# GLA chunk-state matmuls: PSUM placement of the three chunk products, their completion semaphore and the state recurrence that reads them

A Trainium2 kernel in raw Bass, reviewed for correctness before it was run.

## The reference

~~~python
import jax, jax.numpy as jnp
from jax import lax
import numpy as np
D_MODEL = 4096
BATCH = 1
SEQ = 256
DEPTH = 2
MIX_WIDTH = D_MODEL
BRANCH = MIX_WIDTH // 4
S5_GROUP = 16
S5_GROUPS = BRANCH // S5_GROUP
S5_STATE = 64
S5_DT_MIN = 1e-3
S5_DT_MAX = 1e-1
MLA_NOPE = 128
MLA_ROPE = 64
MLA_V = 128
MLA_HEADS = BRANCH // MLA_V
MLA_Q_RANK = D_MODEL * 3 // 16
MLA_KV_RANK = D_MODEL // 8
ROPE_THETA = 10000.0
Q_BLOCK = 128
NEG_INF = -1e30
GLA_HEADS = 4
GLA_DV = BRANCH // GLA_HEADS
GLA_DK = GLA_DV // 2
GLA_GATE_RANK = 16
GLA_TAU = 16.0
GLA_CHUNK = 64
LRU_BLOCKS = 8
LRU_BLOCK_W = BRANCH // LRU_BLOCKS
LRU_CONV = 4
LRU_C = 8.0
NORM_EPS = 1e-6
IN_SIZES = (BRANCH, BRANCH,
            MLA_Q_RANK, MLA_KV_RANK, MLA_ROPE, BRANCH,
            GLA_HEADS * GLA_DK, GLA_HEADS * GLA_DK, BRANCH,
            GLA_GATE_RANK, BRANCH,
            BRANCH, BRANCH)
IN_COLS = 7 * BRANCH + MLA_Q_RANK + MLA_KV_RANK + MLA_ROPE + 2 * GLA_HEADS * GLA_DK + GLA_GATE_RANK
kernel_name = "hybrid_s5_mla_gla_rglru_parallel_heads"
def rms_norm(x, g):
    x32 = x.astype(jnp.float32)
    y = x32 * lax.rsqrt(jnp.mean(x32 * x32, axis=-1, keepdims=True) + NORM_EPS)
    return (y * g.astype(jnp.float32)).astype(x.dtype)
def split_cols(z):
    idx = np.cumsum(IN_SIZES)[:-1].tolist()
    return jnp.split(z, idx, axis=-1)
def linear_scan(a, b):
    def combine(left, right):
        a_l, b_l = left
        a_r, b_r = right
        return a_l * a_r, a_r * b_l + b_r
    _, h = lax.associative_scan(combine, (a, b), axis=1)
    return h
def s5_mixer(u, lam_re, lam_im, b_re, b_im, c_re, c_im, d, log_dt, w_glu, b_glu):
    bsz, seq, _ = u.shape
    f32 = jnp.float32
    lam = lax.complex(lam_re.astype(f32), lam_im.astype(f32))
    dt = jnp.exp(log_dt.astype(f32))[:, None]
    lam_bar = jnp.exp(lam * dt)
    b_c = lax.complex(b_re.astype(f32), b_im.astype(f32))
    b_bar = ((lam_bar - 1.0) / lam)[..., None] * b_c
    c_c = lax.complex(c_re.astype(f32), c_im.astype(f32))
    ug = u.astype(f32).reshape(bsz, seq, S5_GROUPS, S5_GROUP)
    bu = jnp.einsum('blgh,gph->blgp', ug.astype(jnp.complex64), b_bar)
    state = linear_scan(jnp.broadcast_to(lam_bar, bu.shape), bu)
    y = jnp.einsum('blgp,ghp->blgh', state, c_c).real + d.astype(f32) * ug
    y = jax.nn.gelu(y.reshape(bsz, seq, BRANCH))
    y = y * jax.nn.sigmoid(y @ w_glu.astype(f32) + b_glu.astype(f32))
    return y.astype(u.dtype)
def rope(x, positions):
    half = MLA_ROPE // 2
    inv_freq = 1.0 / (ROPE_THETA ** (jnp.arange(half, dtype=jnp.float32) / half))
    ang = positions.astype(jnp.float32)[..., None] * inv_freq
    cos = jnp.cos(ang)[:, :, None, :]
    sin = jnp.sin(ang)[:, :, None, :]
    x32 = x.astype(jnp.float32)
    x1, x2 = x32[..., :half], x32[..., half:]
    return jnp.concatenate([x1 * cos - x2 * sin, x2 * cos + x1 * sin], axis=-1).astype(x.dtype)
def mla_mixer(c_q, c_kv, k_rope, positions, q_norm_g, kv_norm_g, w_uq, w_uk, w_uv):
    bsz, seq, _ = c_q.shape
    dqk = MLA_NOPE + MLA_ROPE
    q = (rms_norm(c_q, q_norm_g) @ w_uq).reshape(bsz, seq, MLA_HEADS, dqk)
    q = jnp.concatenate([q[..., :MLA_NOPE], rope(q[..., MLA_NOPE:], positions)], axis=-1)
    c = rms_norm(c_kv, kv_norm_g)
    k_nope = (c @ w_uk).reshape(bsz, seq, MLA_HEADS, MLA_NOPE)
    v = (c @ w_uv).reshape(bsz, seq, MLA_HEADS, MLA_V)
    k_r = rope(k_rope[:, :, None, :], positions)
    k = jnp.concatenate([k_nope, jnp.broadcast_to(k_r, (bsz, seq, MLA_HEADS, MLA_ROPE))], axis=-1)
    scale = dqk ** -0.5
    n_blk = seq // Q_BLOCK
    q_blocks = q.reshape(bsz, n_blk, Q_BLOCK, MLA_HEADS, dqk).transpose(1, 0, 2, 3, 4)
    key_idx = jnp.arange(seq)
    def attend(args):
        q_blk, blk = args
        s = jnp.einsum('bqhd,bkhd->bhqk', q_blk, k).astype(jnp.float32) * scale
        q_idx = blk * Q_BLOCK + jnp.arange(Q_BLOCK)
        s = jnp.where(key_idx[None, :] <= q_idx[:, None], s, NEG_INF)
        p = jax.nn.softmax(s, axis=-1).astype(v.dtype)
        return jnp.einsum('bhqk,bkhd->bqhd', p, v)
    o = lax.map(attend, (q_blocks, jnp.arange(n_blk)))
    return o.transpose(1, 0, 2, 3, 4).reshape(bsz, seq, MLA_HEADS * MLA_V)
def gla_mixer(q, k, v, g_lr, w_g2, b_g, out_g):
    bsz, seq, _ = q.shape
    n_ch = seq // GLA_CHUNK
    f32 = jnp.float32
    def chunks(t, dim):
        return t.astype(f32).reshape(bsz, n_ch, GLA_CHUNK, GLA_HEADS, dim).transpose(0, 3, 1, 2, 4)
    log_a = jax.nn.log_sigmoid(g_lr.astype(f32) @ w_g2.astype(f32) + b_g.astype(f32)) / GLA_TAU
    qc = chunks(q, GLA_DK) * GLA_DK ** -0.5
    kc = chunks(k, GLA_DK)
    vc = chunks(v, GLA_DV)
    cum = jnp.cumsum(chunks(log_a, GLA_DK), axis=3)
    q_dec = qc * jnp.exp(cum)
    k_inv = kc * jnp.exp(-cum)
    causal = jnp.tril(jnp.ones((GLA_CHUNK, GLA_CHUNK), dtype=bool))
    att = jnp.where(causal, jnp.einsum('bhncd,bhnsd->bhncs', q_dec, k_inv), 0.0)
    o = jnp.einsum('bhncs,bhnsv->bhncv', att, vc)
    total = cum[:, :, :, -1:, :]
    kv = jnp.einsum('bhncd,bhncv->bhndv', kc * jnp.exp(total - cum), vc)
    decay = jnp.exp(total[:, :, :, 0, :])
    def step(s, inp):
        dec, kv_n = inp
        return dec[..., None] * s + kv_n, s
    s0 = jnp.zeros((bsz, GLA_HEADS, GLA_DK, GLA_DV), f32)
    _, s_prev = lax.scan(step, s0, (jnp.moveaxis(decay, 2, 0), jnp.moveaxis(kv, 2, 0)))
    o = o + jnp.einsum('bhncd,bhndv->bhncv', q_dec, jnp.moveaxis(s_prev, 0, 2))
    o = o.transpose(0, 2, 3, 1, 4).reshape(bsz, seq, GLA_HEADS, GLA_DV)
    o = rms_norm(o, out_g.reshape(GLA_HEADS, GLA_DV))
    return o.reshape(bsz, seq, BRANCH).astype(q.dtype)
def rglru_mixer(x, conv_w, conv_b, w_a, b_a, w_x, b_x, lam):
    bsz, seq, _ = x.shape
    f32 = jnp.float32
    xc = lax.conv_general_dilated(
        x, conv_w.reshape(LRU_CONV, 1, BRANCH).astype(x.dtype), window_strides=(1,),
        padding=((LRU_CONV - 1, 0),), dimension_numbers=('NWC', 'WIO', 'NWC'),
        feature_group_count=BRANCH) + conv_b
    xb = xc.astype(f32).reshape(bsz, seq, LRU_BLOCKS, LRU_BLOCK_W)
    r = jax.nn.sigmoid(jnp.einsum('blhi,hij->blhj', xb, w_a.astype(f32))
                       + b_a.astype(f32).reshape(LRU_BLOCKS, LRU_BLOCK_W))
    i = jax.nn.sigmoid(jnp.einsum('blhi,hij->blhj', xb, w_x.astype(f32))
                       + b_x.astype(f32).reshape(LRU_BLOCKS, LRU_BLOCK_W))
    log_a = -LRU_C * r * jax.nn.softplus(-lam.astype(f32).reshape(LRU_BLOCKS, LRU_BLOCK_W))
    gated = jnp.sqrt(-jnp.expm1(2.0 * log_a)) * (i * xb)
    h = linear_scan(jnp.exp(log_a), gated)
    return h.reshape(bsz, seq, BRANCH).astype(x.dtype)
def setup_inputs(seed: int = 0) -> dict:
    key = jax.random.key(seed)
    ks = iter(jax.random.split(key, 48))
    f32 = jnp.float32
    L = DEPTH
    def nrm(shape, scale):
        return jax.random.normal(next(ks), shape, f32) * scale
    def gain(shape):
        return 1.0 + nrm(shape, 0.02)
    x = nrm((BATCH, SEQ, D_MODEL), 1.0)
    offset = jax.random.randint(next(ks), (BATCH, 1), 0, 4096, dtype=jnp.int32)
    positions = offset + jnp.arange(SEQ, dtype=jnp.int32)[None, :]
    norm_g = gain((L, D_MODEL))
    w_in = nrm((L, D_MODEL, IN_COLS), D_MODEL ** -0.5)
    n_idx = jnp.arange(S5_STATE, dtype=f32)
    s5_lambda_re = -0.5 + nrm((L, S5_GROUPS, S5_STATE), 0.01)
    s5_lambda_im = jnp.pi * n_idx + nrm((L, S5_GROUPS, S5_STATE), 0.01)
    s5_b_re = nrm((L, S5_GROUPS, S5_STATE, S5_GROUP), (2 * S5_GROUP) ** -0.5)
    s5_b_im = nrm((L, S5_GROUPS, S5_STATE, S5_GROUP), (2 * S5_GROUP) ** -0.5)
    s5_c_re = nrm((L, S5_GROUPS, S5_GROUP, S5_STATE), (2 * S5_STATE) ** -0.5)
    s5_c_im = nrm((L, S5_GROUPS, S5_GROUP, S5_STATE), (2 * S5_STATE) ** -0.5)
    s5_d = nrm((L, S5_GROUPS, S5_GROUP), 1.0)
    s5_log_dt = jax.random.uniform(next(ks), (L, S5_GROUPS), f32,
                                   float(np.log(S5_DT_MIN)), float(np.log(S5_DT_MAX)))
    s5_w_glu = nrm((L, BRANCH, BRANCH), BRANCH ** -0.5)
    s5_b_glu = nrm((L, BRANCH), 0.01)
    s5_out_g = gain((L, BRANCH))
    mla_q_norm_g = gain((L, MLA_Q_RANK))
    mla_kv_norm_g = gain((L, MLA_KV_RANK))
    mla_w_uq = nrm((L, MLA_Q_RANK, MLA_HEADS * (MLA_NOPE + MLA_ROPE)), MLA_Q_RANK ** -0.5)
    mla_w_uk = nrm((L, MLA_KV_RANK, MLA_HEADS * MLA_NOPE), MLA_KV_RANK ** -0.5)
    mla_w_uv = nrm((L, MLA_KV_RANK, MLA_HEADS * MLA_V), MLA_KV_RANK ** -0.5)
    mla_out_g = gain((L, BRANCH))
    gla_w_gate = nrm((L, GLA_GATE_RANK, GLA_HEADS * GLA_DK), GLA_GATE_RANK ** -0.5)
    gla_b_gate = nrm((L, GLA_HEADS * GLA_DK), 0.1)
    gla_out_g = gain((L, BRANCH))
    lru_conv_w = nrm((L, LRU_CONV, BRANCH), LRU_CONV ** -0.5)
    lru_conv_b = nrm((L, BRANCH), 0.01)
    lru_w_a = nrm((L, LRU_BLOCKS, LRU_BLOCK_W, LRU_BLOCK_W), LRU_BLOCK_W ** -0.5)
    lru_b_a = nrm((L, BRANCH), 0.01)
    lru_w_x = nrm((L, LRU_BLOCKS, LRU_BLOCK_W, LRU_BLOCK_W), LRU_BLOCK_W ** -0.5)
    lru_b_x = nrm((L, BRANCH), 0.01)
    a0 = jax.random.uniform(next(ks), (L, BRANCH), f32, 0.9, 0.999)
    p0 = a0 ** (1.0 / LRU_C)
    lru_lambda = jnp.log(p0) - jnp.log1p(-p0)
    lru_out_g = gain((L, BRANCH))
    w_out = nrm((L, MIX_WIDTH, D_MODEL), MIX_WIDTH ** -0.5)
    final_g = gain((D_MODEL,))
    return {"x": x, "positions": positions, "norm_g": norm_g, "w_in": w_in,
            "s5_lambda_re": s5_lambda_re, "s5_lambda_im": s5_lambda_im,
            "s5_b_re": s5_b_re, "s5_b_im": s5_b_im, "s5_c_re": s5_c_re, "s5_c_im": s5_c_im,
            "s5_d": s5_d, "s5_log_dt": s5_log_dt, "s5_w_glu": s5_w_glu, "s5_b_glu": s5_b_glu,
            "s5_out_g": s5_out_g, "mla_q_norm_g": mla_q_norm_g, "mla_kv_norm_g": mla_kv_norm_g,
            "mla_w_uq": mla_w_uq, "mla_w_uk": mla_w_uk, "mla_w_uv": mla_w_uv, "mla_out_g": mla_out_g,
            "gla_w_gate": gla_w_gate, "gla_b_gate": gla_b_gate, "gla_out_g": gla_out_g,
            "lru_conv_w": lru_conv_w, "lru_conv_b": lru_conv_b, "lru_w_a": lru_w_a, "lru_b_a": lru_b_a,
            "lru_w_x": lru_w_x, "lru_b_x": lru_b_x, "lru_lambda": lru_lambda, "lru_out_g": lru_out_g,
            "w_out": w_out, "final_g": final_g}
def reference(x, positions, norm_g, w_in, s5_lambda_re, s5_lambda_im, s5_b_re, s5_b_im,
              s5_c_re, s5_c_im, s5_d, s5_log_dt, s5_w_glu, s5_b_glu, s5_out_g,
              mla_q_norm_g, mla_kv_norm_g, mla_w_uq, mla_w_uk, mla_w_uv, mla_out_g,
              gla_w_gate, gla_b_gate, gla_out_g, lru_conv_w, lru_conv_b, lru_w_a, lru_b_a,
              lru_w_x, lru_b_x, lru_lambda, lru_out_g, w_out, final_g):
    for l in range(DEPTH):
        h = rms_norm(x, norm_g[l])
        z = h @ w_in[l]
        (s5_u, s5_gate, mla_cq, mla_ckv, mla_kr, mla_gate, gla_q, gla_k, gla_v,
         gla_glr, gla_gate, lru_u, lru_gate) = split_cols(z)
        y_s5 = rms_norm(s5_mixer(s5_u, s5_lambda_re[l], s5_lambda_im[l], s5_b_re[l], s5_b_im[l],
                                 s5_c_re[l], s5_c_im[l], s5_d[l], s5_log_dt[l], s5_w_glu[l],
                                 s5_b_glu[l]), s5_out_g[l]) * jax.nn.silu(s5_gate)
        y_mla = rms_norm(mla_mixer(mla_cq, mla_ckv, mla_kr, positions, mla_q_norm_g[l],
                                   mla_kv_norm_g[l], mla_w_uq[l], mla_w_uk[l], mla_w_uv[l]),
                         mla_out_g[l]) * jax.nn.silu(mla_gate)
        y_gla = gla_mixer(gla_q, gla_k, gla_v, gla_glr, gla_w_gate[l], gla_b_gate[l],
                          gla_out_g[l]) * jax.nn.silu(gla_gate)
        y_lru = rms_norm(rglru_mixer(lru_u, lru_conv_w[l], lru_conv_b[l], lru_w_a[l], lru_b_a[l],
                                     lru_w_x[l], lru_b_x[l], lru_lambda[l]),
                         lru_out_g[l]) * jax.nn.silu(lru_gate)
        y = jnp.concatenate([y_s5, y_mla, y_gla, y_lru], axis=-1)
        x = x + y @ w_out[l]
    return rms_norm(x, final_g)
_drawn_inputs = setup_inputs
def setup_inputs(seed=0):
    import zlib
    import numpy as np
    out = dict(_drawn_inputs(seed))
    spreads = {}
    factors = {'s5_lambda_re': 8.0,
     's5_lambda_im': 2.699,
     's5_b_re': 3.827,
     's5_b_im': 3.781,
     's5_c_re': 3.872,
     's5_c_im': 3.802,
     's5_log_dt': 2.727,
     's5_b_glu': 8.0,
     's5_out_g': 7.333,
     'mla_q_norm_g': 8.0,
     'mla_kv_norm_g': 5.829,
     'mla_out_g': 7.434,
     'gla_b_gate': 3.59,
     'gla_out_g': 7.608,
     'lru_b_a': 8.0,
     'lru_b_x': 8.0,
     'lru_out_g': 7.476,
     'final_g': 2.814}
    for name, (base, spread) in spreads.items():
        noise = np.random.default_rng([zlib.crc32(name.encode()), seed]).standard_normal(out[name].shape)
        drawn = base * np.exp(spread * noise) if base else spread * noise
        out[name] = __import__('jax').numpy.asarray(drawn.astype(out[name].dtype))
    for name, factor in factors.items():
        out[name] = (out[name] * factor).astype(out[name].dtype)
    return out
~~~

## The kernel before

This version passed the check below.

Parts that the change does not touch are left out, as marked.

~~~python
import numpy as np
import concourse.bass as bass
from concourse import mybir
from contextlib import ExitStack
P = 128
L = 2
T = 256
D = 4096
KT = D // P
BR = D // 4
G8 = BR // P
QR, KVR, ROPE = D * 3 // 16, D // 8, 64
CQ, CKV = QR // P, KVR // P
CC = 256
CH_HALF = KT // 2
CH_PAIR = 2 * CH_HALF
CH_GLU = 4
N_PRE, N_MID = 0, 9 * CH_PAIR
N_GATE = N_MID + 2 * CH_PAIR + 4 * CH_GLU
N_OUT = N_GATE + G8 * CH_PAIR
N_LAYER = N_OUT + 8 * CH_PAIR
H_PRE, H_MID, H_GATE = 0, 18, 26
H_OUT = H_GATE + 2 * G8
H_LAYER = H_OUT + 16
C_LAYER = 6
MID_GLU = 3 * CH_HALF
MID_V3 = MID_GLU + 4 * CH_GLU
MID_END = MID_V3 + CH_HALF
Y_LAST = {5: 0, 8: 1, 11: 2, 14: 3, 21: 4, 22: 5}
Y_OUT = {p - 6: p for p in range(6, 16)}
RAW, W2, LOOK = 8, 4, 3
Z_S5, Z_KG, Z_YMLA, Z_QK, Z_LRU, NZ = 0, 10, 11, 12, 20, 36
Z_LATENT = (8, 9, 28, 29, 30, 31, 32, 33, 34, 35)
(C_CONV, C_CONVB, C_BA, C_BX, C_LAM, C_LRUG, C_MLAG, C_GLAG, C_GLAB, C_S5G, C_S5D) = (0, 4, 5, 6, 7, 8, 9, 10, 11,
                                                                                         12, 13)
NPG_IN = 14
C_F0, C_SR, C_NSI, C_R, C_SP2, C_HBA, C_HBX, C_NSP4, NPG = 14, 18, 22, 26, 30, 31, 32, 33, 34
K_PERM1, K_PERM2, K_ID, K_AMASK, K_GMASK, K_CMASK, K_IOTA, NK = 0, 128, 256, 384, 640, 768, 1024, 1280
S_NORM, S_QG, S_KVG, S_BGLU, S_FG, S_INVF, NS = 0, 32, 38, 42, 50, 82, 83
EPS = 1e-6
MAGIC = 12582912.0
TWO_PI = 6.283185
SCALE = float(128 + ROPE) ** -0.5
TAU = 16.0
HEAVY = 1.0e30
def trunk(nc, w, x, pos, const, small, pg_in, s5raw, mlaw_d, mixw_d, s5w_d, wg2_d, out):
    F, R, I = mybir.dt.float32, mybir.dt.float32r, mybir.dt.int32
    ACT, ALU, AX = mybir.ActivationFunctionType, mybir.AluOpType, mybir.AxisListType
    ctx = ExitStack()
    with ctx:
        def sb(name, shape, dt=F):
            return ctx.enter_context(nc.sbuf_tensor(name, shape, dt))
        def sem(name):
            return ctx.enter_context(nc.semaphore(name))
        xres = nc.dram_tensor("xres", (P, KT, T), F).ap()
# ... lines 56 to 121 left out
        ps = ctx.enter_context(nc.psum_tensor("ps", [P, 8, 512], F))
        B_BU, B_Y, B_A, B_B = 4, 5, 6, 7
        BANKS_BU = (B_BU, B_B)
# ... lines 125 to 156 left out
        qk_ready, att_ready, ket_copied, att_masked = (sem("qk_ready"), sem("att_ready"), sem("ket_copied"),
                                                       sem("att_masked"))
        kvs_ready, st_ready, og_ready, yg_ready, yg_squared = (sem("kvs_ready"), sem("st_ready"), sem("og_ready"),
                                                               sem("yg_ready"), sem("yg_squared"))
        silu_ready, glu_ready, glu_tanh, glu_squared, y2_ready = (
# ... lines 162 to 227 left out
        def _(pe):
            mm = nc.tensor.matmul
            def chunk(n0, c, half, tokens=False, tiles=(0, 1), nk=KT, src=hb):
                kcs = 2 * (c % (nk // 2))
                pe.wait_ge(w2_ready, n0 + (c + 1))
                for kk in range(2):
                    k = kcs + kk
                    for j in tiles:
                        acc = ps[:, 2 * half + j, :]
                        s = c % W2
                        if tokens:
                            a_hi, a_lo = src[:, k, 0, P * j:P * j + P], src[:, k, 1, P * j:P * j + P]
                            m_both, m_hi = w2[:, s, kk, :, :].rearrange("p a c -> p (a c)"), w2[:, s, kk, 0, :]
                        else:
                            a_hi, a_lo = w2[:, s, kk, 0, P * j:P * j + P], w2[:, s, kk, 1, P * j:P * j + P]
                            m_both, m_hi = src[:, k, :, :].rearrange("p a c -> p (a c)"), src[:, k, 0, :]
                        if k > 0:
                            mm(acc[:, T:], a_lo, m_hi, start=False, stop=False, skip_group_check=True)
                        last = mm(acc, a_hi, m_both, start=(k == 0), stop=(k == nk - 1), skip_group_check=True)
                        if k == 0:
                            last = mm(acc[:, T:], a_lo, m_hi, start=False, stop=False, skip_group_check=True)
                last.then_inc(chunk_done, 1)
            def columns(sums, bank):
                for i, tiles in enumerate(sums):
                    for b in range(2):
                        for n, s in enumerate(tiles):
                            last = mm(ps[:, bank, 2 * i + b:2 * i + b + 1], s[:, P * b:P * b + P], ones[:, :],
                                      start=(n == 0), stop=(n == len(tiles) - 1))
                last.then_inc(cols_ready, 1)
            def spread(dsts, count):
                pe.wait_ge(rcol_ready, count)
                for i, d in enumerate(dsts):
                    for b in range(2):
                        last = mm(d[:, P * b:P * b + P], rcol[:, 2 * i + b:2 * i + b + 1].to_broadcast([P, P]),
                                  kc[:, K_ID:K_ID + P], start=True, stop=True)
                last.then_inc(rstd_ready, 1)
            def s5_in(it, q):
# ... lines 265 to 268 left out
                for a in range(2):
                    for j in (2 * q, 2 * q + 1):
                        r = slice(32 * j, 32 * j + 32)
                        last = mm(ps[:, BANKS_BU[j % 2], T * a:T * a + T], s5w[r, a, :], us[r, :],
                                  start=True, stop=True)
                last.then_inc(bu_ready, 1)
            def s5_out(it):
# ... lines 276 to 278 left out
                for a in range(2):
                    for j in range(4):
                        last = mm(ps[32 * j:32 * j + 32, B_Y, 0:T], cprime[:, a, j, :], states[j][:, a, :],
                                  start=(a == 0), stop=(a == 1), skip_group_check=True)
                last.then_inc(state_used, 1)
# ... lines 284 to 295 left out
            with pe.Fori(0, L) as l:
# ... lines 297 to 307 left out
                def pre_pair(i, steps, one=False):
                    n0, h0 = n_l + i * CH_PAIR, h_l + i * 2
                    for c in range(CH_PAIR):
                        if c % CH_HALF == 0:
                            pe.wait_ge(acc_read, h0 + (c // CH_HALF + 1))
                        chunk(n0, c, c // CH_HALF, tiles=(0,) if one and c >= CH_HALF else (0, 1))
                        if c in steps:
                            steps[c]()
# ... lines 316 to 320 left out
                def k_turn():
                    pe.wait_ge(acc_read, h_l + H_MID + 2)
                    mm(ps[:, B_A, 0:T], kc[0:ROPE, K_PERM1:K_PERM1 + P], kg[0:ROPE, :], start=True,
                       stop=True).then_inc(kperm_ready, 1)
                def k_sum():
                    pe.wait_ge(krot_ready, l + 1)
                    mm(ps[:, B_A, 0:T], kc[:, K_PERM2:K_PERM2 + P], qr[:, :], start=True,
                       stop=True).then_inc(ksum_ready, 1)
                def latent_columns():
# ... lines 330 to 336 left out
                steps.update({3: k_turn, 6: k_sum, 33: lambda: s5_out(l * G8 + 7), 46: latent_columns,
                              50: lambda: spread([ps[:, B_B, 0:T], ps[:, B_B, T:]], c_l + 2), 70: glu_columns,
                              74: lambda: spread([ps[:, B_BU, 0:T]], c_l + 3)})
                for c in range(MID_END):
                    m, v = (c - MID_GLU) // CH_GLU, c // CH_HALF
                    if c < MID_GLU or c >= MID_V3:
                        h = H_MID + (v if c < MID_GLU else 7)
                        if c % CH_HALF == 0:
                            pe.wait_ge(acc_read, h_l + (h + 1))
                        chunk(n_l + N_MID, c, h % 2, tokens=True)
                    else:
                        h = H_MID + 3 + m
                        if c % CH_GLU == 0:
# ... lines 350 to 355 left out
                def gate_pair(g, last=False):
                    it = l * G8 + g
                    n0, h0 = n_l + N_GATE + g * CH_PAIR, h_l + H_GATE + g * 2
                    def lru_gates():
                        pe.wait_ge(xc_ready, it + 1)
                        pe.wait_ge(mix_loaded, it * 16 + 16)
                        pe.wait_ge(st_ready, it + 1)
                        mm(ps[:, B_B, 0:T], mixw[:, 0, :], xc[:, :], start=True, stop=True)
                        mm(ps[:, B_B, T:], mixw[:, 1, :], xc[:, :], start=True, stop=True).then_inc(ri_ready, 1)
                    def mla_q():
                        pe.wait_ge(qw_loaded, it * 16 + 16)
                        pe.wait_ge(latents_ready, 10 * l + 10)
                        pe.wait_ge(yg_ready, it + 1)
                        for part in range(2):
                            for k in range(CQ):
                                last = mm(ps[:, B_A, T * part:T * part + T],
                                          mlaw[:, T * k + P * part:T * k + P * part + P], zb[:, Z_LATENT[k], :],
                                          start=(k == 0), stop=(k == CQ - 1))
                        last.then_inc(q_ready, 1)
                    def mla_kv():
                        pe.wait_ge(kvw_loaded, it * 16 + 16)
                        pe.wait_ge(qr_ready, it + 1)
                        for k in range(CKV):
                            mm(ps[:, B_A, 0:T], mlaw[:, P * k:P * k + P], zb[:, Z_LATENT[CQ + k], :],
                               start=(k == 0), stop=(k == CKV - 1))
                        for b in range(2):
                            for k in range(CKV):
                                last = mm(ps[:, B_A, T + P * b:T + P * b + P], zb[:, Z_LATENT[CQ + k], P * b:P * b + P],
                                          mlaw[:, KVR + P * k:KVR + P * k + P], start=(k == 0), stop=(k == CKV - 1))
                        last.then_inc(kv_ready, 1)
                    def mla_scores():
                        pe.wait_ge(kv_copied, it + 1)
                        for b in range(2):
                            o = ps[:, B_A, P * b:P * b + P * (b + 1)]
                            mm(o, qn[:, P * b:P * b + P], kv[:, 0, 0:P * (b + 1)], start=True, stop=False)
                            last = mm(o, qr[:, P * b:P * b + P], kext[:, 0:P * (b + 1)], start=False, stop=True)
                        last.then_inc(sc_ready, 1)
                    def mla_turn():
                        pe.wait_ge(probn_ready, it + 1)
                        for b in range(3):
                            last = nc.tensor.transpose(ps[:, B_A, P * b:P * b + P], prob[:, b, :], kc[:, K_ID:K_ID + P])
                        last.then_inc(pt_ready, 1)
                    def mla_out():
                        pe.wait_ge(pt_copied, it + 1)
                        mm(ps[:, B_A, 0:P], kv[:, 1, 0:P], probt[:, 0, :], start=True, stop=True)
                        mm(ps[:, B_A, P:T], kv[:, 1, 0:P], probt[:, 1, :], start=True, stop=False)
                        mm(ps[:, B_A, P:T], kv[:, 1, P:T], probt[:, 2, :], start=False, stop=True).then_inc(o_ready, 1)
                    def gla_gate():
                        pe.wait_ge(wg2_loaded, it * 16 + 16)
                        pe.wait_ge(lru_act, it + 2)
                        mm(ps[:, B_B, 0:T], wg2[64:80, :], kg[64:80, :], start=True, stop=True).then_inc(la_ready, 1)
                    def gla_scores():
                        pe.wait_ge(qk_ready, it + 1)
                        pe.wait_ge(ym_ready, it + 2)
                        for b in range(2):
                            mm(ps[:, B_A, P * b:P * b + P], ki[:, P * b:P * b + P], qd[:, P * b:P * b + P],
                               start=True, stop=True)
                        for b in range(2):
                            last = nc.tensor.transpose(ps[:, B_A, T + P * b:T + P * b + P], ke[:, P * b:P * b + P],
                                                       kc[:, K_ID:K_ID + P])
                        last.then_inc(att_ready, 1)
                    def gla_states():
                        pe.wait_ge(ket_copied, it + 1)
                        pe.wait_ge(cum_ready, it + 1)
                        pe.wait_ge(vs_ready, it + 1)
                        mm(ps[:, B_B, 0:P], probt[0:64, 0, :], vs[0:64, 0, :], start=True, stop=True)
                        mm(ps[:, B_B, 2 * P:3 * P], probt[0:64, 1, :], vs[0:64, 1, :], start=True,
                           stop=True).then_inc(kvs_ready, 1)
                    def gla_states2():
                        pe.wait_ge(kvs_ready, it * 2 + 1)
                        mm(ps[:, B_B, P:2 * P], probt[64:128, 0, :], vs[64:128, 0, :], start=True,
                           stop=True).then_inc(kvs_ready, 1)
                    def gla_out():
                        pe.wait_ge(att_masked, it + 1)
                        pe.wait_ge(st_ready, it + 2)
                        for b in range(2):
                            mm(ps[:, B_A, P * b:P * b + P], vs[:, b, :], attm[:, b, :], start=True, stop=True)
                            for c in (1,) if b == 0 else (2, 3):
                                r = slice(64 * c, 64 * c + 64)
                                last = mm(ps[:, B_A, r], st[:, c - 1, :], qd[:, r], start=False, stop=True,
                                          skip_group_check=True)
                        last.then_inc(og_ready, 1)
                    def gla_columns():
                        pe.wait_ge(yg_squared, l * G8 + 6)
                        pe.wait_ge(st_ready, it + 1)
                        columns([(ssq[:, i, :],) for i in (2, 3, 4)], B_B)
                    def gla_spread():
                        spread([ps[:, B_BU, T:], ps[:, B_Y, 0:T], ps[:, B_Y, T:]], c_l + 4)
                    def lru_mla_columns():
                        pe.wait_ge(yl_squared, it + 1)
                        pe.wait_ge(ym_squared, it + 1)
                        pe.wait_ge(st_ready, it + 2)
                        columns([(ssq[:, 0, :],), (ssq[:, 1, :],)], B_B)
                    steps = {0: [mla_q], 4: [lru_gates], 5: [mla_kv], 7: [mla_scores], 8: [gla_gate],
                             17: [mla_turn], 20: [mla_out], 22: [gla_scores], 25: [gla_states, gla_states2],
                             29: [gla_out]}
                    if last:
                        steps[0] = [gla_columns, mla_q]
                        steps[3] = [gla_spread]
                        steps[28] = [lru_mla_columns]
                        steps[31] = [lambda: spread([ps[:, B_B, 0:T], ps[:, B_B, T:]], c_l + 5)]
                    for c in range(CH_PAIR):
                        if c % CH_HALF == 0:
                            pe.wait_ge(acc_read, h0 + (c // CH_HALF + 1))
                        chunk(n0, c, c // CH_HALF)
                        for step in steps.get(c, ()):
                            step()
                with pe.Fori(0, G8 - 1) as g:
                    gate_pair(g)
                gate_pair(G8 - 1, last=True)
                for c in range(CH_PAIR):
                    if c % CH_HALF == 0:
                        pe.wait_ge(acc_read, h_l + (H_OUT + c // CH_HALF + 1))
                    if c < CH_HALF:
                        pe.wait_ge(h_ready, l * 32 + (16 + c + 1))
                    chunk(n_l + N_OUT, c, c // CH_HALF, src=gl if c % CH_HALF < 4 else hb)
                    if c == 1:
                        pe.wait_ge(yg_squared, l * G8 + G8)
                        pe.wait_ge(yg_ready, l * G8 + (G8 + 1))
                        columns([(ssq[:, 5, :],)], B_A)
                    if c == 5:
                        spread([ps[:, B_A, 0:T]], c_l + 6)
                with pe.Fori(1, 8) as i:
                    n0, h0 = n_l + N_OUT + i * CH_PAIR, h_l + H_OUT + i * 2
                    for c in range(CH_PAIR):
                        if c % CH_HALF == 0:
                            pe.wait_ge(acc_read, h0 + (c // CH_HALF + 1))
                        chunk(n0, c, c // CH_HALF, src=gl if c % CH_HALF < 4 else hb)
            pe.wait_ge(sx_ready, L + 1)
            pe.wait_ge(last_squared, L + 1)
            columns([(sx, ssq[:, 0, :], ssq[:, 1, :])], B_Y)
            spread([ps[:, B_BU, 0:T]], C_LAYER * L + 1)
        @block.scalar
        def _(act):
            own = Own(act, act_own)
            A = nc.scalar.activation
            EPS1, EPS4, HALF_PI, ONE = cst[:, 0:1], cst[:, 1:2], cst[:, 2:3], cst[:, 3:4]
            def hi(n0, c):
                s, d = (c + LOOK) % RAW, (c + LOOK) % W2
                act.wait_ge(raw_loaded[s], n0 * (16 // RAW) + 16 * ((c + LOOK) // RAW + 1))
# ... lines 496 to 552 left out
            with act.Fori(0, L) as l:
# ... lines 554 to 563 left out
                def pre_pair(i, steps, one=False):
                    n0, h0 = n_l + i * CH_PAIR, h_l + i * 2
                    for c in range(CH_PAIR):
# ... lines 567 to 569 left out
                        if c % CH_HALF == CH_HALF - 1:
                            evac(h0 + c // CH_HALF, c // CH_HALF, n0 + (c + 1), 1 if one and c >= CH_HALF else 2)
                def lam_exponent():
                    act.wait_ge(lam_ready, l + 1)
# ... lines 574 to 619 left out
                for c in range(MID_END):
# ... lines 621 to 623 left out
                    if c % CH_HALF == CH_HALF - 1 and (c < MID_GLU or c >= MID_V3):
                        h = H_MID + (c // CH_HALF if c < MID_GLU else 7)
                        evac(h_l + h, h % 2, n_l + (N_MID + c + 1))
                own.restart()
                def split_y(p):
                    if p >= 4:
                        act.wait_ge(chunk_done, n_l + (N_GATE + 7 * CH_PAIR + CH_HALF + p + 1 + W2))
                    split_hi(p, l * 32 + (16 + p + 1), gl if p < 4 else hb)
                def gate_pair(g, last=False):
                    it = l * G8 + g
# ... lines 634 to 636 left out
                    def lru_tanh():
                        act.wait_ge(ri_ready, it + 1)
                        act.wait_ge(yl_ready, it + 1)
                        own.do(A(trti[:, 0, :], ps[:, B_B, 0:T], ACT.Tanh, bias=pg[:, C_HBA:C_HBA + 1], scale=0.5))
                        A(trti[:, 1, :], ps[:, B_B, T:], ACT.Tanh, bias=pg[:, C_HBX:C_HBX + 1],
                          scale=0.5).then_inc(lru_act, 1)
                        own.wait()
# ... lines 644 to 660 left out
                    def mla_exp():
# ... lines 662 to 664 left out
                        A(prob[:, 1:3, :], prob[:, 1:3, :], ACT.Exp, bias=row[:, 3:4], scale=SCALE,
                          accum_out=row[:, 5:6]).then_inc(prob_ready, 1)
                    def mla_turn():
                        act.wait_ge(pt_ready, it + 1)
                        A(probt[:, :, :].rearrange("p a t -> p (a t)"), ps[:, B_A, 0:3 * P], ACT.Copy).then_inc(pt_copied, 1)
                    def mla_out():
                        act.wait_ge(o_ready, it + 1)
                        act.wait_ge(iter_done, it + 1)
# ... lines 673 to 675 left out
                    def gla_gate():
                        act.wait_ge(la_ready, it + 1)
                        A(ga[:, :], ps[:, B_B, 0:T], ACT.Abs, bias=pg[:, C_GLAB:C_GLAB + 1]).then_inc(la_abs, 1)
                        act.wait_ge(la_abs, it + 1)
                        own.do(A(gb[:, :], ga[:, :], ACT.Exp, scale=-1.0))
# ... lines 681 to 687 left out
                    def gla_rest(chunks):
                        for c in chunks:
                            r = slice(64 * c, 64 * c + 64)
                            last = A(gb[:, r], cum[:, r], ACT.Exp, bias=tot[:, c:c + 1], scale=-1.0 / TAU)
                            if c < 3:
                                own.do(last)
                            else:
                                last.then_inc(gla_exp, 1)
                    def gla_turn():
                        act.wait_ge(att_ready, it + 1)
                        A(probt[:, 0:2, :].rearrange("p a t -> p (a t)"), ps[:, B_A, T:], ACT.Copy).then_inc(ket_copied, 1)
                    def gla_out():
                        act.wait_ge(og_ready, it + 1)
# ... lines 701 to 723 left out
                    steps = {0: [inputs], 2: [mla_q], 4: [lru_tanh], 6: [mla_kv],
                             9: [lru_root], 10: [exp_set, gla_gate], 11: [lru_exp, gla_ln], 12: [mla_exp],
                             14: [gla_decays], 15: [lambda: gla_rest((0, 1))], 16: [lambda: gla_rest((2, 3))],
                             17: [silu_set], 18: [mla_turn], 19: [first_gates], 20: [first_silu], 21: [mla_out],
                             23: [gla_turn], 26: [next_mix], 30: [gla_out]}
                    def gla_root():
                        act.wait_ge(cols_ready, c_l + 4)
                        A(ncol[:, 0:6], ps[:, B_B, 0:6], ACT.Sqrt, bias=EPS1, scale=1.0 / (BR // 4)).then_inc(rms_ready, 1)
                    if last:
                        steps[1] = [gla_root, silu_set]
# ... lines 734 to 798 left out
        def _(dve):
            own = Own(dve, dve_own)
            V = nc.vector
# ... lines 802 to 872 left out
            def s5_steps(it, g, first=False, more=True):
                steps = {}
                for j in range(4):
                    for d, f in ((1, s5_rotate), (2, s5_rotate2), (3, s5_sum), (4, s5_scan), (5, s5_back), (7, s5_state)):
                        steps[8 * j + d] = [lambda f=f, j=j: f(it, j)]
                steps[3] = ([] if first else [lambda: s5_tail(it - 1, g - 1)]) + [lambda: s5_scalars(g)] + steps[3]
                return steps
            dve.sem_inc(acc_read, 2)
# ... lines 881 to 901 left out
            for i in range(8):
                part = (sx if i == 0 else ke if i % 2 else nf)[:, :] if i < 6 else ssq[:, i - 6, :]
                dve.wait_ge(squares_made, i + 1)
                if 3 <= i < 6:
# ... lines 906 to 916 left out
            with dve.Fori(0, L) as l:
# ... lines 918 to 1005 left out
                def latent(k):
                    if k == 0:
                        dve.wait_ge(rstd_ready, c_l + 2)
                    r = ps[:, B_B, 0:T] if k < CQ else ps[:, B_B, T:]
                    V.scalar_tensor_tensor(out=zb[:, Z_LATENT[k], :], in0=zb[:, Z_LATENT[k], :],
                                           scalar=sm[:, S_QG + k:S_QG + k + 1], in1=r, op0=ALU.mult,
# ... lines 1012 to 1032 left out
                def pre_pair(i, steps, dst=None):
                    for c in range(CH_PAIR):
# ... lines 1035 to 1037 left out
                        if c % CH_HALF == CH_HALF - 1:
                            h = c // CH_HALF
                            z = zb[:, bass.ds(i * 4 + 2 * h, 2), :] if dst is None else dst[h]
                            evac(h_l + (i * 2 + h), h, z, z.shape[1])
                pre_pair(1, {0: [s5_turns], 4: [s5_scale], 6: [s5_scale2], 14: [lru_softplus]},
# ... lines 1043 to 1076 left out
                for c in range(MID_END):
# ... lines 1078 to 1080 left out
                    if c % CH_HALF == CH_HALF - 1 and (c < MID_GLU or c >= MID_V3):
                        v = c // CH_HALF if c < MID_GLU else 3
                        h = H_MID + (v if c < MID_GLU else 7)
                        evac(h_l + h, h % 2, vb[:, 2 * v:2 * v + 2, :, :].rearrange("p g t d -> p t g d"))
                own.restart()
                def gate_pair(g, last=False):
                    it = l * G8 + g
                    n0, h0 = n_l + N_GATE + g * CH_PAIR, h_l + H_GATE + g * 2
                    def conv(d):
                        if d == 1:
                            dve.wait_ge(xc_begun, it + 1)
                        else:
                            own.wait()
                        last = V.scalar_tensor_tensor(out=xc[:, d:], in0=zb[:, g + Z_LRU, 0:T - d],
                                                      scalar=pg[:, C_CONV + 3 - d:C_CONV + 4 - d], in1=xc[:, d:],
                                                      op0=ALU.mult, op1=ALU.add)
                        if d < 3:
                            own.do(last)
                        else:
                            last.then_inc(xc_ready, 1)
                    def lru_in():
# ... lines 1102 to 1115 left out
                        V.tensor_tensor(qr[:, :], ps[:, B_A, T:], rope[:, :], ALU.mult).then_inc(qr_ready, 1)
                    def row_max():
                        dve.wait_ge(sc_ready, it + 1)
                        own.pause()
                        own.do(V.tensor_tensor_reduce(prob[:, 0, :], ps[:, B_A, 0:P], kc[:, K_AMASK + P:K_AMASK + 2 * P], 1.0,
                                                      -3.0e38, ALU.add, ALU.max, row[:, 0:1]))
                        own.do(V.tensor_tensor_reduce(prob[:, 1:3, :].rearrange("p a t -> p (a t)"), ps[:, B_A, P:3 * P],
                                                      kc[:, K_AMASK:K_AMASK + 2 * P], 1.0, -3.0e38, ALU.add, ALU.max,
                                                      row[:, 1:2]))
                        own.wait()
                        V.tensor_scalar(row[:, 2:4], row[:, 0:2], -SCALE, None, ALU.mult).then_inc(max_ready, 1)
                    def prob_norm():
                        dve.wait_ge(prob_ready, it + 1)
                        own.chain(V.reciprocal(row[:, 6:8], row[:, 4:6]))
                        own.do(V.tensor_scalar(prob[:, 0, :], prob[:, 0, :], row[:, 6:7], None, ALU.mult))
                        own.wait()
                        V.tensor_scalar(prob[:, 1:3, :], prob[:, 1:3, :], row[:, 7:8], None,
                                        ALU.mult).then_inc(probn_ready, 1)
                    def gla_log():
                        dve.wait_ge(la_act, it + 1)
                        own.chain(V.tensor_scalar(qd[:, :], ps[:, B_B, 0:T], pg[:, C_GLAB:C_GLAB + 1], 0.0, ALU.add, ALU.min))
                        own.do(V.tensor_tensor(qd[:, :], qd[:, :], gb[:, :], ALU.subtract))
                    def gla_cum():
                        own.wait()
                        own.chain(V.tensor_tensor_scan(cum[:, :], kc[:, K_CMASK:K_CMASK + T], qd[:, :], 0.0, ALU.mult,
                                                       ALU.add))
                        V.tensor_scalar(tot[:, :], cum[:, 63::64], 1.0 / TAU, None, ALU.mult).then_inc(cum_ready, 1)
                    def gla_qk():
                        dve.wait_ge(gla_exp, it + 1)
                        dve.wait_ge(yl_ready, it + 2)
                        q, k = zb[:, (g // 2) * 2 + Z_QK, :], zb[:, (g // 2) * 2 + (Z_QK + 1), :]
                        own.do(V.scalar_tensor_tensor(out=qd[:, :], in0=q, scalar=float(P) ** -0.5, in1=ep[:, :],
                                                      op0=ALU.mult, op1=ALU.mult))
                        own.do(V.tensor_tensor(ki[:, :], k, ga[:, :], ALU.mult))
                    def gla_k():
                        k = zb[:, (g // 2) * 2 + (Z_QK + 1), :]
                        own.wait()
                        V.tensor_tensor(ke[:, :], k, gb[:, :], ALU.mult).then_inc(qk_ready, 1)
                    def gla_mask():
                        dve.wait_ge(ket_copied, it + 1)
                        own.pause()
                        m = kc[:, K_GMASK:K_GMASK + P].bitcast(I).unsqueeze(1).to_broadcast([P, 2, P])
                        V.copy_predicated(attm[:, :, :], m, ps[:, B_A, 0:T].rearrange("p (b s) -> p b s", b=2))\
                            .then_inc(att_masked, 1)
                    def gla_state():
                        dve.wait_ge(kvs_ready, it * 2 + 2)
                        own.do(V.tensor_copy(st[:, 0, :], ps[:, B_B, 0:P]))
                    def gla_state2():
                        own.wait()
                        for c in (1, 2):
                            last = V.scalar_tensor_tensor(out=st[:, c, :], in0=st[:, c - 1, :],
                                                          scalar=ep[:, 64 * c + 63:64 * c + 64],
                                                          in1=ps[:, B_B, P * c:P * c + P], op0=ALU.mult, op1=ALU.add)
                            if c == 1:
                                own.chain(last)
                        last.then_inc(st_ready, 1)
                    def first_gates():
                        evac(h0, 0, gate[:, 0, :, :])
                    def gated(dst, y, c_gain, gt):
                        own.do(V.scalar_tensor_tensor(out=dst, in0=y[:, :], scalar=pg[:, c_gain:c_gain + 1], in1=gt,
                                                      op0=ALU.mult, op1=ALU.mult))
                    def lru_gated():
                        dve.wait_ge(silu_ready, it * 2 + 1)
                        dve.wait_ge(yl_squared, it + 1)
                        gated(zb[:, g + Z_LRU, :], yl, C_LRUG, gate[:, 0, 0, :])
                    def mla_gated():
                        dve.wait_ge(ym_squared, it + 1)
                        gated(zb[:, g + Z_YMLA, :], ym, C_MLAG, gate[:, 0, 1, :])
                    def second_gates():
                        evac(h0 + 1, 1, gate[:, 1, :, :])
                    def second_gated():
                        dve.wait_ge(silu_ready, it * 2 + 2)
                        z = zb[:, g + Z_S5, :]
                        own.do(V.scalar_tensor_tensor(out=z, in0=z, scalar=pg[:, C_S5G:C_S5G + 1], in1=gate[:, 1, 1, :],
                                                      op0=ALU.mult, op1=ALU.mult))
                        dve.wait_ge(yg_squared, it + 1)
                        gated(vb[:, g, :, :].rearrange("p t d -> p (t d)"), yg, C_GLAG, gate[:, 1, 0, :])
                        own.wait()
                        dve.sem_inc(iter_done, 1)
                    steps = {0: [lambda: conv(1), lambda: conv(2)], 1: [lambda: conv(3)], 3: [q_rotate],
                             9: [row_max], 12: [lru_in, gla_log], 13: [gla_cum], 14: [prob_norm], 15: [lru_in2],
                             16: [lru_scan], 17: [gla_qk], 18: [gla_k], 19: [first_gates], 24: [gla_mask],
                             26: [gla_state], 27: [gla_state2], 29: [lru_gated], 30: [mla_gated]}
                    if last:
                        steps[2] = [lambda: reciprocals(c_l + 4, 6)]
                        for at, p in Y_LAST.items():
                            steps[at] = steps.get(at, []) + [lambda p=p: y_mul(p, l * 32 + 16)]
                        steps[30] = steps[30] + [lambda: reciprocals(c_l + 5, 4)]
                    for c in range(CH_PAIR):
                        lo(n0, c)
                        if c == 0:
                            dve.wait_ge(pg_ready, it + 1)
                        if last and c == 14:
                            dve.wait_ge(rstd_ready, c_l + 4)
                        for step in steps.get(c, ()):
                            step()
                    if not last:
                        second_gates()
# ... lines 1214 to 1258 left out
        def _(pool):
            own = Own(pool, pool_own)
            G = nc.gpsimd
# ... lines 1262 to 1269 left out
            for i in range(1, 6):
                pool.wait_ge(x_ready, i + 1)
                G.tensor_tensor(sx[:, :], sx[:, :], (ke if i % 2 else nf)[:, :], ALU.add).then_inc(x_added, 1)
                pool.wait_ge(x_added, i)
            pool.sem_inc(sx_ready, 1)
# ... lines 1275 to 1332 left out
            with pool.Fori(0, L) as l:
# ... lines 1334 to 1344 left out
                for k in range(CQ + CKV):
                    dst, z = ssq[:, 2 if k < CQ else 3, :], zb[:, Z_LATENT[k], :]
                    if k in (0, CQ):
                        G.tensor_tensor(dst, z, z, ALU.mult).then_inc(latent_squared, 1)
                    else:
                        add_square(dst, z, latent_squared)
                    pool.wait_ge(latent_squared, 10 * l + (k + 1))
# ... lines 1352 to 1354 left out
                def add_pair(m):
                    pool.wait_ge(y2_squared, l * 4 + (m + 1))
                    a, b = hf[m % 2][:, 0, :], hf[m % 2][:, 1, :]
                    if m == 0:
                        G.tensor_tensor(sx[:, :], a, b, ALU.add).then_inc(glu_squared, 1)
                    else:
                        own.chain(G.tensor_tensor(sx[:, :], sx[:, :], a, ALU.add))
                        G.tensor_tensor(sx[:, :], sx[:, :], b, ALU.add).then_inc(glu_squared, 1)
# ... lines 1363 to 1368 left out
                def split_y(p):
                    split_lo(p, l * 32 + (16 + p + 1), gl if p < 4 else hb)
                def gate_pair(g, last=False):
                    it = l * G8 + g
# ... lines 1373 to 1376 left out
                    own.pause()
                    own.do(G.tensor_copy(vs[:, :, :], vb[:, g, :, :]))
                    own.wait()
                    pool.sem_inc(vs_ready, 1)
# ... lines 1381 to 1392 left out
                    pool.wait_ge(yg_ready, it + 2)
                    s = 5 if last else g // 2 + 2
                    add_square(ssq[:, s, :], yg[:, :], yg_squared)
                    pool.wait_ge(yg_squared, it + 1)
# ... lines 1397 to 1454 left out
def kernel(**inputs):
# ... lines 1456 to 1466 left out
    small[:, 0, S_INVF] = np.tile(fp(1) / fp(10000.0) ** f, 4)
# ... lines 1468 to 1513 left out
    aps = {k: nc.dram_tensor(f"in_{k}", a.shape, mybir.dt.from_np(a.dtype), kind="ExternalInput").ap()
           for k, a in arrays.items()}
    out = nc.dram_tensor("out", (P, KT, T), mybir.dt.float32, kind="ExternalOutput").ap()
# ... lines 1517 to 1520 left out
~~~

## The change

The three per-chunk products K^T V of the gated linear attention branch come from two different row groups of the PE array, and the odd chunk previously had to wait for the even ones because all three shared bank `B_B`. The change sends the odd chunk's product to the free upper half of `B_A`, so that the two row groups write different banks and can overlap. The extra step `gla_states2` and its same-engine wait go away, `kvs_ready` rises once per group instead of twice, and the Vector engine reads chunk 1 from its new place.

~~~diff
--- before.py
+++ after.py
@@ -418,13 +418,10 @@
                         pe.wait_ge(ket_copied, it + 1)
                         pe.wait_ge(cum_ready, it + 1)
                         pe.wait_ge(vs_ready, it + 1)
                         mm(ps[:, B_B, 0:P], probt[0:64, 0, :], vs[0:64, 0, :], start=True, stop=True)
+                        mm(ps[:, B_A, T:T + P], probt[64:128, 0, :], vs[64:128, 0, :], start=True, stop=True)
                         mm(ps[:, B_B, 2 * P:3 * P], probt[0:64, 1, :], vs[0:64, 1, :], start=True,
-                           stop=True).then_inc(kvs_ready, 1)
-                    def gla_states2():
-                        pe.wait_ge(kvs_ready, it * 2 + 1)
-                        mm(ps[:, B_B, P:2 * P], probt[64:128, 0, :], vs[64:128, 0, :], start=True,
                            stop=True).then_inc(kvs_ready, 1)
                     def gla_out():
                         pe.wait_ge(att_masked, it + 1)
                         pe.wait_ge(st_ready, it + 2)
@@ -446,9 +443,9 @@
                         pe.wait_ge(ym_squared, it + 1)
                         pe.wait_ge(st_ready, it + 2)
                         columns([(ssq[:, 0, :],), (ssq[:, 1, :],)], B_B)
                     steps = {0: [mla_q], 4: [lru_gates], 5: [mla_kv], 7: [mla_scores], 8: [gla_gate],
-                             17: [mla_turn], 20: [mla_out], 22: [gla_scores], 25: [gla_states, gla_states2],
+                             17: [mla_turn], 20: [mla_out], 22: [gla_scores], 25: [gla_states],
                              29: [gla_out]}
                     if last:
                         steps[0] = [gla_columns, mla_q]
                         steps[3] = [gla_spread]
@@ -1157,16 +1154,17 @@
                         m = kc[:, K_GMASK:K_GMASK + P].bitcast(I).unsqueeze(1).to_broadcast([P, 2, P])
                         V.copy_predicated(attm[:, :, :], m, ps[:, B_A, 0:T].rearrange("p (b s) -> p b s", b=2))\
                             .then_inc(att_masked, 1)
                     def gla_state():
-                        dve.wait_ge(kvs_ready, it * 2 + 2)
+                        dve.wait_ge(kvs_ready, it + 1)
                         own.do(V.tensor_copy(st[:, 0, :], ps[:, B_B, 0:P]))
                     def gla_state2():
                         own.wait()
                         for c in (1, 2):
                             last = V.scalar_tensor_tensor(out=st[:, c, :], in0=st[:, c - 1, :],
                                                           scalar=ep[:, 64 * c + 63:64 * c + 64],
-                                                          in1=ps[:, B_B, P * c:P * c + P], op0=ALU.mult, op1=ALU.add)
+                                                          in1=ps[:, B_A, T:T + P] if c == 1 else ps[:, B_B, 2 * P:3 * P],
+                                                          op0=ALU.mult, op1=ALU.add)
                             if c == 1:
                                 own.chain(last)
                         last.then_inc(st_ready, 1)
                     def first_gates():
~~~

## The check

The check is the build for the chip, then a run in the instruction-level simulator with its race detector on. The run must end, and the outputs must be finite and agree with the reference within bounds. The ways it can end:

A. it passes
B. a data race: two accesses to the same memory (SBUF, PSUM or DRAM) that nothing orders, a PSUM bank conflict among them
C. a semaphore race: a wait that different increments can meet, or an increment or clear that is not ordered with a wait and can change what the wait sees
D. deadlock or hang: instructions wait on each other for ever, whether the build finds the cycle, the simulator stops, or the run times out
E. NaN or inf turns up in an output or on the way
F. wrong values: finite, but they differ from the reference by more than the check allows
G. a read of memory that was never written or still holds another tile's data, or an access out of bounds
H. the build refuses the kernel: no space, an operand or instruction that the hardware rules do not allow, or a check of the builder such as low-precision accumulation
I. the chip stops the program with an error

## The review, before the run

**Semaphore counts.** `kvs_ready` used to rise twice per iteration against `it * 2 + 2`. It now rises once, on the third matmul, against `it + 1`. Matmuls complete in program order, so that increment covers all three products. `s5_in` already relies on one increment on the last matmul across row groups. No other wait on `kvs_ready` is visible. Safe.

**Row groups on the PE.** `probt[0:64, ...]` uses rows 0-63 and `probt[64:128, 0, :]` uses rows 64-127. The row-0 products go to `B_B` and the row-64 product to `B_A`, so the two row tiles never share a bank. `BANKS_BU` uses the same idiom. Safe.

**Shapes and readers.** The destination `ps[:, B_A, T:T + P]` is 128 fp32 columns, and `gla_state2` reads the same slice for `c == 1`. For `c == 2` it still reads `2 * P:3 * P` of `B_B`. Each STT has one PSUM tensor input. The numerics are unchanged.

**Written bits.** `start=True` in `B_A` clears the bits of the whole bank but no data. The `gla_scores` groups are already closed, and `gla_out` opens its own groups. Safe.

**`B_A` after the new write.** `gla_out` waits `st_ready, it + 2`, which follows the DVE read of `B_A[T:T+P]`. ACT's `gla_out` waits `og_ready`. The next `mla_q` waits `yg_ready`. Safe.

**`B_A` before the new write.** `gla_scores` fills `B_A[0:T]` with scores and `B_A[T:]` with the transposed `ke`. There are two readers:
- ACT `gla_turn` reads `B_A[T:]` and raises `ket_copied`. `gla_states` waits for it, so the overwrite of `T:T+P` is ordered.
- DVE `gla_mask` reads `ps[:, B_A, 0:T]` with `copy_predicated` and raises `att_masked`. It starts after the same `ket_copied`.

`gla_states` waits only `ket_copied`, `cum_ready` and `vs_ready`. The first matmul that waits for `att_masked` is in `gla_out`, at step 29. Before the change this was harmless, because `gla_states` touched only `B_B`. Now a PE write and a DVE read of one bank, on all 128 partitions, are both released by `ket_copied`.

**Is there an indirect order?**
- `cum_ready` comes from DVE step 13, before `gla_mask` at step 24.
- `vs_ready` comes from the Pool copy of `vb`. Its preceding waits are hidden, but nothing about `vs` needs this iteration's mask.
- `w2_ready` for chunk 25: with `LOOK = 3`, as in `hi`, the lo half of chunk 25 is made by DVE `lo(n0, 22)`. `gla_mask` is issued after `lo(n0, 24)`, which serves chunk 27. The PE can therefore reach `gla_states` with DVE still short of step 24. Even a lookahead of one would leave the pair unordered.
- In the other direction, `lo(24)` needs only about chunk 23 done, so the mask does not have to follow the matmul either.

The columns are disjoint, so values would survive a byte-level view. The Trainium skill's PSUM page states that collisions are per bank and 32-partition quadrant, even at disjoint columns, and that hardware does not arbitrate. The kernel follows this rule elsewhere: `gla_mask` itself waits for `ket_copied` although ACT only reads the other half, and the removed `gla_states2` wait served disjoint columns of one bank.

In practice the mask probably finishes while the PE is in chunks 24-25, so a check that looks only at overlap in simulated time might miss it. A happens-before check would not. The missing line is `pe.wait_ge(att_masked, it + 1)` ahead of the `B_A` matmul.

**Deadlock.** The change removes one wait and adds none, so it creates no cycle.

**Least trusted place:** `mm(ps[:, B_A, T:T + P], probt[64:128, 0, :], ...)` against `gla_mask`.

Chances: A 0.15, B 0.77, C 0.02, D 0.02, E 0.01, F 0.01, G 0.01, H 0.005, I 0.005.

Forecast: B

## The result

The version failed with a data race.

~~~text
PsumBankConflict: PSUM bank conflict (core 0): DVE READ(ps) and the earlier PE WRITE(ps) both use PSUM bank 6, partitions 0-31, and nothing orders them: the earlier instruction is PE instruction #3281 and engine DVE is only synchronized with PE instructions through #3263. Two engines may not access one 2048-byte PSUM bank within the same 32-partition quadrant at the same time, reads included and whether or not their bytes overlap (here partitions 0-127 on PE and 0-127 on DVE): the bank is one single-ported RAM per partition and the hardware does not arbitrate. On trn2 the NEFF runs to completion and NRT reports TRAINIUM_NC_ERROR_TYPE_PSUM_COLLISION (NRT_EXEC_COMPLETED_WITH_ERR, code 1004), a colliding read can return corrupted data and a colliding Activation or DVE write is mostly dropped; measured for every pairing of a PE write, an Activation read or write and a DVE read or write in one block, clean across quadrants and across banks. Order the two with a semaphore wait, or put them on different banks. (neuron-cc's scheduler fences such pairs, in a pass concourse does not run; Tile serializes the accesses to each PSUM bank.)
Prior Instruction I-3853 :  PE Matmult out=[dt.float32@ps_set+3328:[[4096, 128], [1, 128]]] in=[dt.float32@vs_set+16384:[[256, 64], [1, 128]], dt.float32@probt_set+24576:[[384, 64], [1, 128]]] start_tensor_calc=True stop_tensor_calc=True tile_size=(64, 128) tile_position=(64, 0) 
Current Instruction I-10466 : DVE CopyPredicated out=[dt.float32@attm_set:[[256, 128], [1, 256]]] in=[dt.int32@kc_set+640:[[1280, 128], [0, 2], [1, 128]], dt.float32@ps_set+3072:[[4096, 128], [1, 256]]]  update:S[att_masked]++1
  Fi
~~~

## The repair

A later version passed the same check. Against the failing version:

~~~diff
--- before.py
+++ after.py
@@ -412,20 +412,22 @@
                                start=True, stop=True)
                         for b in range(2):
                             last = nc.tensor.transpose(ps[:, B_A, T + P * b:T + P * b + P], ke[:, P * b:P * b + P],
                                                        kc[:, K_ID:K_ID + P])
                         last.then_inc(att_ready, 1)
                     def gla_states():
                         pe.wait_ge(ket_copied, it + 1)
                         pe.wait_ge(cum_ready, it + 1)
                         pe.wait_ge(vs_ready, it + 1)
+                        if last:
+                            pe.wait_ge(hf_ready, l * 32 + (16 + 5 + 1))
                         mm(ps[:, B_B, 0:P], probt[0:64, 0, :], vs[0:64, 0, :], start=True, stop=True)
-                        mm(ps[:, B_A, T:T + P], probt[64:128, 0, :], vs[64:128, 0, :], start=True, stop=True)
+                        mm(ps[:, B_Y, 0:P], probt[64:128, 0, :], vs[64:128, 0, :], start=True, stop=True)
                         mm(ps[:, B_B, 2 * P:3 * P], probt[0:64, 1, :], vs[0:64, 1, :], start=True,
                            stop=True).then_inc(kvs_ready, 1)
                     def gla_out():
                         pe.wait_ge(att_masked, it + 1)
                         pe.wait_ge(st_ready, it + 2)
                         for b in range(2):
                             mm(ps[:, B_A, P * b:P * b + P], vs[:, b, :], attm[:, b, :], start=True, stop=True)
                             for c in (1,) if b == 0 else (2, 3):
                                 r = slice(64 * c, 64 * c + 64)
@@ -1156,19 +1158,19 @@
                             .then_inc(att_masked, 1)
                     def gla_state():
                         dve.wait_ge(kvs_ready, it + 1)
                         own.do(V.tensor_copy(st[:, 0, :], ps[:, B_B, 0:P]))
                     def gla_state2():
                         own.wait()
                         for c in (1, 2):
                             last = V.scalar_tensor_tensor(out=st[:, c, :], in0=st[:, c - 1, :],
                                                           scalar=ep[:, 64 * c + 63:64 * c + 64],
-                                                          in1=ps[:, B_A, T:T + P] if c == 1 else ps[:, B_B, 2 * P:3 * P],
+                                                          in1=ps[:, B_Y, 0:P] if c == 1 else ps[:, B_B, 2 * P:3 * P],
                                                           op0=ALU.mult, op1=ALU.add)
                             if c == 1:
                                 own.chain(last)
                         last.then_inc(st_ready, 1)
                     def first_gates():
                         evac(h0, 0, gate[:, 0, :, :])
                     def gated(dst, y, c_gain, gt):
                         own.do(V.scalar_tensor_tensor(out=dst, in0=y[:, :], scalar=pg[:, c_gain:c_gain + 1], in1=gt,
                                                       op0=ALU.mult, op1=ALU.mult))
~~~

## Which parts matter

Each of these was run through the same check:

- only the part of the repair at lines 421 to 422 (from `mm(ps[:, B_B, 0:P], probt[0:64, 0, :], vs[0:64, 0, :], start=True, sto`) of the failing version: gave wrong values ("output 0 (1, 256, 4096): relative error 2.168e-01 (under 2e-2 is asked for); farthest at (0, 129, 3690): -7.264116287231445 for 1.6358120441436768")
- only the part of the repair at lines 1165 to 1165 (from `in1=ps[:, B_A, T:T + P] if c == 1 else ps[:, B_B, 2 * P:3 * P],`) of the failing version: failed with a data race, as before

## Why

The fault is that the write and a read of bank 6 are both released by one semaphore, and nothing orders one against the other. The change put the odd chunk's product here:

`mm(ps[:, B_A, T:T + P], probt[64:128, 0, :], vs[64:128, 0, :], start=True, stop=True)`

`B_A` is bank 6. The lower half of that bank still holds the GLA scores at this point, and `gla_mask` on the Vector engine reads them with `copy_predicated` from `ps[:, B_A, 0:T]`.

The tool's addresses agree. `ps_set+3328` is 6 × 512 + 256, the start of `B_A[T:]`. `ps_set+3072` is 6 × 512, the start of `B_A[0:T]`. Both accesses cover partitions 0-127. Their columns do not overlap, but the check goes by bank and quadrant.

**The order of events.** `gla_scores` at step 22 fills both halves of `B_A`. ACT's `gla_turn` copies the upper half and raises `ket_copied`.
- On the PE, `gla_states` at step 25 waits for `ket_copied`, `cum_ready` and `vs_ready`. `cum_ready` is raised at DVE step 13, before the mask at step 24.
- On the DVE, `gla_mask` waits for the same `ket_copied`.
- `att_masked`, which says that `gla_mask` has read the scores, is first waited for on the PE in `gla_out` at step 29.

**The instruction numbers.** The gap from #3263 to #3281 is 18. Each `chunk` call in `gate_pair` issues 8 matmuls, so chunks 24 and 25 give 16. The first two matmuls of `gla_states` make 18, if waits are not numbered. The DVE was then ordered after the PE's work only through chunk 23. That fits a four-slot `w2` with a lookahead of 3, where preparing chunk 27 at DVE step 24 reuses chunk 23's slot. The body of `lo` is left out, so this match is an inference.

**The repair.** It has two matching edits and a guard.
- The PE writes the product to `ps[:, B_Y, 0:P]`, which is bank 5. Between `ket_copied` and `att_masked` the PE then no longer writes bank 6.
- `gla_state2` reads chunk 1 from the same place.
- `if last: pe.wait_ge(hf_ready, l * 32 + (16 + 5 + 1))` holds the write in the last trip. In that trip `gla_spread` has put factors in both halves of `B_Y`, and `Y_LAST` has the DVE run `y_mul` up to p = 5 at step 22. The body of `y_mul` is left out, so that the wait covers the last read of `B_Y` is inferred from its count.

The part runs separate the two edits. With only the PE part, the run ended in wrong values (relative error 2.168e-01) and no race was reported. `gla_state2` then still read `B_A[T:T + P]`, which by the code holds the transposed `ke`. With only the DVE part, the race stayed. So the PE edit removes the conflict, and the DVE edit keeps the values right. Together they cure the fault, because the two engines use different banks.

The single increment of `kvs_ready` and the wait `it + 1` are the same in the failing and passing versions, so they are not at fault.

**Not settled.** The `hf_ready` wait was tested only together with the move to `B_Y`. Without it, `w2_ready` for chunk 25 would, by the same inference about `lo`, show only that the DVE had passed `lo(n0, 22)`, which comes before `y_mul(5)`, so it looks necessary (not run). Keeping `B_A` and adding `pe.wait_ge(att_masked, it + 1)` before that matmul should also order the pair, at the price of making the PE wait for the mask (not run).

## On a chip

It can do harm on a chip whenever the two accesses overlap in time. The Trainium skill's PSUM page says that a PE write and a Vector read on one bank and quadrant raise `PSUM_COLLISION` even at disjoint columns, that the run ends with status 1004, and that the read can return wrong data. No run above shows how often the two would really overlap on hardware.

## The review in hindsight

The forecast was right, and it named the pair the tool reported. The deciding step was listing both readers of `B_A`, noting that `gla_states` waits only for `ket_copied`, `cum_ready` and `vs_ready`, and then testing the indirect route: "`lo(24)` needs only about chunk 23 done". The tool's #3263, 18 instructions before the write, fits that count.

Two points need a note.
- The review guessed that "In practice the mask probably finishes while the PE is in chunks 24-25". The report names the PE write as the earlier of the two, so the guess was not borne out in the simulator. The review did not rest its verdict on it.
- It cited the wait in `gla_states2` beside the one in `gla_mask`. Both sides of the `gla_states2` wait are PE matmuls on different row groups; these also collide per bank and quadrant, but as a case apart from two engines.

The wait it proposed was not the repair taken; that moved the product to `B_Y`.

## What to carry to other kernels

When a product moves to a "free" half of a PSUM bank, list every engine that still uses the other half of that bank, because the rule goes by bank and 32-partition quadrant, not by column. A semaphore that releases both the new writer and an old reader orders neither against the other; look for a wait on the reader's own completion. If the product moves to another bank instead, change writer and reader together, and check that bank's users in the special last trip as well.
